# A change to a kernel

A Trainium2 kernel in raw Bass for eight cores. Each change is traced through the code before it is run; then its result is given, and at the end why.

## The inputs

From the reference program:

~~~python
D_MODEL = 1024
BATCH = 1
SEQ = 1024
DEPTH = 1
GMLP_WIDTH = D_MODEL
GMLP_GROUPS = 8
GMLP_GROUP_DIM = GMLP_WIDTH // GMLP_GROUPS
GMLP_CHUNK = 128
HGRN_HEADS = 8
HGRN_DK = 128
HGRN_DV = D_MODEL // HGRN_HEADS
HGRN_KEY_WIDTH = HGRN_HEADS * HGRN_DK
HGRN_VAL_WIDTH = HGRN_HEADS * HGRN_DV
HGRN_CHUNK = 64
HGRN_SCALE = HGRN_DK ** -0.5
N_BRANCHES = 2
D_FF = -(-(8 * D_MODEL) // (3 * 256)) * 256
IN_SIZES = (GMLP_WIDTH, GMLP_WIDTH, HGRN_KEY_WIDTH, HGRN_KEY_WIDTH,
            HGRN_VAL_WIDTH, HGRN_VAL_WIDTH, D_MODEL, D_MODEL)
IN_WIDTH = sum(IN_SIZES)
NORM_EPS = 1e-6
kernel_name = "gmlp_hgrn2_gated_hybrid_block"
_drawn_inputs = setup_inputs
def setup_inputs(seed: int = 0) -> dict:
    key = jax.random.key(seed)
    ks = jax.random.split(key, 16)
    f32 = jnp.float32
    def normal(k, shape, scale):
        return jax.random.normal(k, shape, f32) * scale
    return {
        "x": normal(ks[0], (BATCH, SEQ, D_MODEL), 1.0),
        "norm_mix_g": 1.0 + normal(ks[1], (DEPTH, D_MODEL), 0.05),
        "w_in": normal(ks[2], (DEPTH, D_MODEL, IN_WIDTH), D_MODEL ** -0.5),
        "gmlp_ln_g": 1.0 + normal(ks[3], (DEPTH, GMLP_WIDTH), 0.05),
        "gmlp_ln_b": normal(ks[4], (DEPTH, GMLP_WIDTH), 0.02),
        "gmlp_w_s": normal(ks[5], (DEPTH, GMLP_GROUPS, GMLP_CHUNK, GMLP_CHUNK), GMLP_CHUNK ** -0.5),
        "gmlp_b_s": 1.0 + normal(ks[6], (DEPTH, GMLP_GROUPS, GMLP_CHUNK), 0.1),
        "hgrn_lb_table": normal(ks[7], (DEPTH + 1, HGRN_KEY_WIDTH), 0.5),
        "hgrn_norm_g": 1.0 + normal(ks[8], (DEPTH, HGRN_DV * HGRN_HEADS), 0.05),
        "w_branch_a": normal(ks[9], (DEPTH, GMLP_WIDTH, D_MODEL), GMLP_WIDTH ** -0.5),
        "w_branch_b": normal(ks[10], (DEPTH, HGRN_VAL_WIDTH, D_MODEL), HGRN_VAL_WIDTH ** -0.5),
        "w_out": normal(ks[11], (DEPTH, D_MODEL, D_MODEL), D_MODEL ** -0.5),
        "norm_ffn_g": 1.0 + normal(ks[12], (DEPTH, D_MODEL), 0.05),
        "w_gate_up": normal(ks[13], (DEPTH, D_MODEL, 2 * D_FF), D_MODEL ** -0.5),
        "w_down": normal(ks[14], (DEPTH, D_FF, D_MODEL), D_FF ** -0.5),
        "norm_final_g": 1.0 + normal(ks[15], (D_MODEL,), 0.05),
    }
def setup_inputs(seed=0):
    import zlib
    import numpy as np
    out = dict(_drawn_inputs(seed))
    spreads = {}
    factors = {'gmlp_ln_g': 4.974,
     'gmlp_ln_b': 24.535,
     'hgrn_norm_g': 3.755,
     'gmlp_b_s': 2.959,
     'norm_ffn_g': 2.784}
    for name, (base, spread) in spreads.items():
        noise = np.random.default_rng([zlib.crc32(name.encode()), seed]).standard_normal(out[name].shape)
        drawn = base * np.exp(spread * noise) if base else spread * noise
        out[name] = __import__('jax').numpy.asarray(drawn.astype(out[name].dtype))
    for name, factor in factors.items():
        out[name] = (out[name] * factor).astype(out[name].dtype)
    return out
~~~

## The kernel

This version passes the check below. Parts that the changes do not touch are left out, as marked.

~~~python
from contextlib import ExitStack
import concourse.bass as bass
from concourse import mybir
F32 = mybir.dt.float32
F32R = mybir.dt.float32r
I32 = mybir.dt.int32
ACT = mybir.ActivationFunctionType
ALU = mybir.AluOpType
AX = mybir.AxisListType
P = 128
CORES = 8
T = 1024
# ... lines 13 to 15 left out
D = 1024
KC = D // P
H = 512
# ... lines 19 to 21 left out
D_FF = -(-(8 * D) // (3 * 256)) * 256
FC = D_FF // P
NGU = -(-D_FF // H)
GU_LAST = D_FF - (NGU - 1) * H
# ... lines 26 to 28 left out
UNITS = (["V0"] + [f"F{h}" for h in range(HEADS)] + ["q", "g", "ga", "v", "u", "gb", "V1", "wa", "wb", "wo"]
         + [f"gu{j}" for j in range(NGU)] + ["down"])
OWN_UNITS = ("q", "g", "ga", "v", "u", "gb")
LATE_UNITS = UNITS[UNITS.index("wa"):]
def tiles_of(unit):
# ... lines 34 to 37 left out
    if unit == "down":
        return FC
# ... lines 40 to 42 left out
PAIRS = {
    "wb": [(0, 0), (0, 1), (1, 0), (0, 2), (0, 3), (1, 1), (1, 2), (1, 3)],
    "wo": [(0, 0), (0, 1), (1, 0), (0, 2), (0, 3), (1, 1), (1, 2), (1, 3)],
    "down": [(0, pair) for pair in range(FC // 2 - 1)] + [(1, pair) for pair in range(4)] + [(0, FC // 2 - 1)]
    + [(1, pair) for pair in range(4, FC // 2)],
}
LEFT_DOWN = PAIRS["down"].index((0, FC // 2 - 1))
def pieces(unit, s):
    if unit in PAIRS:
        half, pair = PAIRS[unit][s]
        return [(2 * pair, 0, H, half), (2 * pair + 1, H, H, half)]
    if unit == f"gu{NGU - 1}":
        w = GU_LAST
        return [(k, 2 * w * i + w * half, w, half) for i, k in enumerate((2 * s, 2 * s + 1)) for half in (0, 1)]
    return [(s, H * half, H, half) for half in (0, 1)]
def steps_of(unit, first=0, last=None):
# ... lines 59 to 66 left out
STEPS = (
# ... lines 68 to 73 left out
    + [step for unit in ["wa", "wb", "wo"] + [f"gu{j}" for j in range(NGU)] + ["down"] for step in steps_of(unit)])
def act_steps(j):
    after = UNITS[UNITS.index(f"gu{j}") + 1]
    n = tiles_of(after)
    return [(after, 0), (after, 6), (after, 7)] if n > 7 else [(after, 0), ("down", 1), ("down", 2)]
# ... lines 79 to 94 left out
def done(unit, last=None):
    return DONE[TILE[unit, tiles_of(unit) - 1 if last is None else last]]
# ... lines 97 to 113 left out
    before, had, placed = {}, {}, {}
# ... lines 115 to 124 left out
        before[s] = load
# ... lines 126 to 152 left out
def build(nc, x_t, x_own, w_stream, vectors, rows, final_row, w_spatial, rms_row, out):
    with ExitStack() as ctx:
# ... lines 155 to 164 left out
        ones, ident, causal = sb("ones", [P, P]), sb("ident", [P, P]), sb("causal", [P, P])
# ... lines 166 to 187 left out
        x1_hi, x1_lo, silu0, silu1, act0, act1 = overlay(
            ("x1_hi", [P, KC, P], F32R), ("x1_lo", [P, KC, P], F32R),
            ("silu0", [P, H], F32), ("silu1", [P, H], F32), ("act0", [P, H], F32), ("act1", [P, H], F32))
        raw += overlay(*[(f"x_apart{i}", [P, D], F32) for i in range(KC - X_APART)])
        values = sb("values", [P, KC, H])
        squares_tail = v_norm
        ssq, squares0, squares1 = overlay(("ssq", [P, T], F32), ("squares0", [P, T], F32), ("squares1", [P, T], F32))
        rms_ve, rms_t = squares0, squares1
        m_hi, m_lo, resid = overlay(("m_hi", [P, KC, P], F32R), ("m_lo", [P, KC, P], F32R), ("resid", [P, D], F32))
        k_tok = sb("k_tok", [P, HB, NPC, P])
        act_hi, act_lo = overlay(("act_hi", [P, FC, P], F32R), ("act_lo", [P, FC, P], F32R))
# ... lines 199 to 208 left out
        (final_g,) = overlay(("final_g", [P, D], F32))
# ... lines 210 to 214 left out
        gained = s_gate
# ... lines 216 to 223 left out
        proj = [ctx.enter_context(nc.psum_tensor(f"proj{i}", [P, 2 * H], F32)) for i in range(2)]
        ps_a = ctx.enter_context(nc.psum_tensor("ps_a", [P, 2 * H], F32))
        ps_b = ctx.enter_context(nc.psum_tensor("ps_b", [P, 2 * H], F32))
# ... lines 227 to 231 left out
        w_hi_ready, w_lo_ready, tiles_done = sem("w_hi_ready"), sem("w_lo_ready"), sem("tiles_done")
# ... lines 233 to 260 left out
        x1_ready, x1_turned, x1_hi_ready, x1_lo_ready = (
            sem("x1_ready"), sem("x1_turned"), sem("x1_hi_ready"), sem("x1_lo_ready"))
        silu_ready, act_ready, act_turned, act_hi_ready, act_lo_ready = (
            sem("silu_ready"), sem("act_ready"), sem("act_turned"), sem("act_hi_ready"), sem("act_lo_ready"))
        ms_ready, x2_ready, x2_squared = sem("ms_ready"), sem("x2_ready"), sem("x2_squared")
        x2_gained, fin_step, fin_guess, left_ready, right_ready = (
            sem("x2_gained"), sem("fin_step"), sem("fin_guess"), sem("left_ready"), sem("right_ready"))
# ... lines 268 to 272 left out
        def halved(ap, b):
            return ap[:, H * b:H * b + H]
        def heads_of(b):
            return slice(HB * b, HB * b + HB)
        def v_bank(c):
            return halved([proj[0], ps_a, ps_b, proj[1]][c // 2], c % 2)
        def proj_of(unit):
            if unit[0] == "F":
                return ps_b if unit == "F1" else proj[1]
            return proj[LATE_UNITS.index(unit) % 2 if unit in LATE_UNITS else 0]
        def wait_ended(engine, half, c):
            at = V_ENDS[half].index(c)
            if at < KC - 1:
                engine.wait_ge(v_bank_done, (KC - 1) * half + at + 1)
            else:
                engine.wait_ge(tiles_done, done(f"V{half}"))
# ... lines 289 to 292 left out
        def act_bank(j):
            return halved([ps_a, ps_b][j // 2 % 2], j % 2)
        def block_width(j):
            return GU_LAST if j == NGU - 1 else H
        @block.sync
        def _(sp):
            for kind, t in STREAM:
                if kind == "x0":
                    sp.dma_start(halved(raw[RAW_PLACE["x", 0][0]], t), halved(x_t[:, 0, :], t)).then_inc(x0_loaded[t], 16)
                    continue
                if kind == "w0":
                    sp.dma_start(halved(raw[raw_slot(0)], t), halved(w_stream[0], t)).then_inc(w0_loaded[t], 16)
# ... lines 305 to 309 left out
                elif before:
                    sp.wait_ge(tiles_done, DONE[before[1]])
                elif slot in LATE_RAW:
                    sp.wait_ge(tiles_done, done("V1", LATE_RAW[slot]))
                sp.dma_start(raw[slot][:], x_t[:, t, :] if kind == "x" else w_stream[t]).then_inc(raw_loaded[slot], 16)
            sp.wait_ge(right_ready, 1)
            sp.dma_start(out[:, LEFT:D], gained[:, LEFT:D]).then_inc(out_stored, 16)
            sp.wait_ge(left_ready, 1)
            sp.dma_start(out[:, 0:LEFT], gained[:, 0:LEFT]).then_inc(out_stored, 16)
            sp.wait_ge(out_stored, 32)
        @block.gpsimd
        def _(pool):
# ... lines 322 to 324 left out
            nc.gpsimd.memset(ident[:], 0.0).then_inc(pool_const, 1)
            nc.gpsimd.memset(causal[:], 1.0).then_inc(pool_const, 1)
            pool.wait_ge(pool_const, 2)
            nc.gpsimd.affine_select(out=ident[:], in_=ident[:], compare_op=ALU.not_equal, fill=1.0, base=0,
# ... lines 329 to 353 left out
            pool.dma_start(resid[:], x_own).then_inc(late_loaded, 16)
            pool.dma_start(final_g[:], final_row.broadcast_to([P, D])).then_inc(late_loaded, 16)
        @block.scalar
        def _(act):
            def split_hi(t):
# ... lines 359 to 361 left out
                if before:
                    act.wait_ge(tiles_done, DONE[before[1]])
                elif h in LATE_HI:
                    act.wait_ge(tiles_done, done("V1", LATE_HI[h]))
                nc.scalar.copy(w_hi[h][:], raw[slot][:]).then_inc(w_hi_ready, 1)
            def split_w0(b):
                act.wait_ge(w0_loaded[b], 16)
                nc.scalar.copy(halved(w_hi[hi_slot(0)], b), halved(raw[raw_slot(0)], b)).then_inc(w0_hi_ready, 1)
            def split_x0(b):
                act.wait_ge(x0_loaded[b], 16)
                nc.scalar.activation(halved(h_hi[:, 0, :], b), halved(raw[RAW_PLACE["x", 0][0]], b), ACT.Copy,
# ... lines 373 to 378 left out
            def square_x(k):
                if k >= 3:
                    act.wait_ge(ssq_step, k - 2)
                nc.scalar.activation((squares_of(k) if k else ssq)[:], raw[RAW_PLACE["x", k][0]][:], ACT.Square
# ... lines 383 to 386 left out
            def read_values(half):
                if half:
# ... lines 389 to 392 left out
                for c in READ_ACT[half]:
                    wait_ended(act, half, c)
                    if half == 0 and c == 0:
# ... lines 396 to 404 left out
            def read_own(unit, out, func, scale):
                act.wait_ge(tiles_done, done(unit))
# ... lines 407 to 411 left out
                nc.scalar.activation(out, proj_of(unit)[:], func, scale=scale).then_inc(own_read, 1)
            def keep_state(b):
# ... lines 414 to 416 left out
                nc.scalar.copy(state[:], by_head(halved(ps_b, 0))).then_inc(state_ready, 1)
# ... lines 418 to 436 left out
            def square_o(b):
                act.wait_ge(o_done, b + 1)
                act.wait_ge(cum_ready, b + 1)
                nc.scalar.activation(o_sq[:], by_head(halved(ps_b, 0)), ACT.Square).then_inc(o_sq_ready, 1)
# ... lines 441 to 449 left out
            def silu_block(j):
                unit, w = f"gu{j}", block_width(j)
                act.wait_ge(tiles_done, done(unit))
# ... lines 453 to 455 left out
                nc.scalar.activation([silu0, silu1][j % 2][:, 0:w], proj_of(unit)[:, 0:w], ACT.Silu,
# ... lines 457 to 460 left out
            act.dma_start(halved(raw[raw_slot(0)], 0), halved(w_stream[0], 0)).then_inc(w0_loaded[0], 16)
# ... lines 462 to 480 left out
            for i, (unit, s) in enumerate(STEPS):
# ... lines 482 to 511 left out
                elif at == ("wa", 7):
                    act.wait_ge(ya_ready, 1)
                    split_turned(o_hi[1][:], halved(ps_b, 1), o_turned, 2, o_hi_ready)
                elif at == ("wb", 6):
                    split_turned(m_hi[:, 0:4, :], halved(ps_a, 0), m_turned, 1, m_hi_ready)
                elif at == ("wo", 0):
                    split_turned(m_hi[:, 4:8, :], halved(ps_a, 1), m_turned, 2, m_hi_ready)
                elif at == ("wo", 5):
                    split_x1(0)
                elif at == ("gu0", 1):
                    split_x1(1)
                elif at == ("gu0", 7):
                    guess(R_FFN, small_r[:, 0:1], small_ve[:, 0:1])
                for j in range(NGU):
                    if at == act_steps(j)[0]:
                        silu_block(j)
                    if at == act_steps(j)[2]:
                        split_act(j)
                for t in SPLITS_AT[i]:
                    split_hi(t)
                if at == ("F1", 1):
                    sigmoid_f(0)
                elif at == ("q", 1):
                    sigmoid_f(1)
                elif at == ("g", 2):
                    sigmoid_f(2)
                elif at == ("g", 3):
                    act.wait_ge(q_turned, 1)
                    nc.scalar.copy(qry[:], by_head(ps_b[:])).then_inc(qry_ready, 1)
                elif at == ("ga", 1):
                    sigmoid_f(3)
                elif at == ("ga", 4):
                    log_f(0)
                elif at == ("ga", 6):
                    exps(0)
                elif at == ("v", 0):
                    keep_state(0)
                elif at == ("v", 1):
                    copy_cross(0)
                    sigmoid_f(4)
                elif at == ("v", 4):
                    square_o(0)
                elif at == ("v", 5):
                    guess(R_HEADS[0], small_r[:], small_ve[:])
                elif at == ("F5", 7):
                    split_turned(o_hi[0][:], halved(ps_b, 1), o_turned, 1, o_hi_ready)
                elif at == ("u", 1):
                    sigmoid_f(5)
                elif at == ("u", 2):
                    guess(R_LN, small_r[:, 0:1], small_ve[:, 0:1])
                elif at == ("gb", 1):
                    sigmoid_f(6)
                elif at == ("gb", 6):
                    split_turned(a_hi[:], ps_b[:], a_turned, 1, a_hi_ready)
                elif at == ("V1", 0):
                    sigmoid_f(7)
                elif at == ("V1", 2):
                    log_f(1)
                elif at == ("V1", 4):
# ... lines 571 to 580 stand in the diff
            nc.scalar.activation(small_r[:, 0:1], x2_sums[:, 1:2], ACT.Abs_reciprocal_sqrt, scale=1.0 / D,
                                 bias=small_t[:, 1:2]).then_inc(fin_guess, 1)
            act.wait_ge(fin_step, 5)
            act.wait_ge(x2_gained, 1)
            nc.scalar.activation(gained[:, 0:LEFT], gained[:, 0:LEFT], ACT.Copy, scale=small_r[:, 1:2]
                                 ).then_inc(left_ready, 1)
        @block.vector
        def _(dve):
            def split_lo(t):
                hi, lo, src = w_hi[hi_slot(t)], w_lo(t), raw[raw_slot(t)]
                dve.wait_ge(w_hi_ready, t)
                nc.vector.tensor_tensor(lo[:], src[:], f32(hi[:]), ALU.subtract).then_inc(w_lo_ready, 1)
            def split_w0(b):
                hi, lo, src = (halved(a, b) for a in (w_hi[hi_slot(0)], w_lo(0), raw[raw_slot(0)]))
                dve.wait_ge(w0_hi_ready, b + 1)
                nc.vector.tensor_tensor(lo, src, f32(hi), ALU.subtract).then_inc(w0_lo_ready, 1)
            def split_x0(b):
                dve.wait_ge(h_hi_ready, b + 1)
                nc.vector.scalar_tensor_tensor(out=halved(h_lo[:, 0, :], b), in0=halved(raw[RAW_PLACE["x", 0][0]], b),
                                               scalar=vecs[:, V_MIX, 0:1], in1=f32(halved(h_hi[:, 0, :], b)),
                                               op0=ALU.mult, op1=ALU.subtract).then_inc(h_lo_ready, 1)
            def split_x(k):
                dve.wait_ge(h_hi_ready, k + 2)
                nc.vector.scalar_tensor_tensor(out=h_lo[:, k, :], in0=raw[RAW_PLACE["x", k][0]][:],
                                               scalar=vecs[:, V_MIX, k:k + 1], in1=f32(h_hi[:, k, :]),
                                               op0=ALU.mult, op1=ALU.subtract).then_inc(h_lo_ready, 1)
            def add_squares(k):
                dve.wait_ge(sq_ready, k + 1)
                if k > 1:
                    dve.wait_ge(ssq_step, k - 1)
                nc.vector.tensor_tensor(ssq[:], ssq[:], squares_of(k)[:], ALU.add).then_inc(ssq_step, 1)
            def refine(n, r, ve, tmp):
                dve.wait_ge(root_guess, n + 1)
                nc.vector.tensor_tensor(tmp, r, r, ALU.mult).then_inc(root_step, 1)
                dve.wait_ge(root_step, 4 * n + 2)
                nc.vector.scalar_tensor_tensor(out=tmp, in0=ve, scalar=-0.5, in1=tmp, op0=ALU.mult, op1=ALU.mult
                                               ).then_inc(root_step, 1)
                dve.wait_ge(root_step, 4 * n + 3)
                nc.vector.scalar_tensor_tensor(out=r, in0=tmp, scalar=1.5, in1=r, op0=ALU.add, op1=ALU.mult
                                               ).then_inc(root_step, 1)
                dve.wait_ge(root_step, 4 * n + 4)
            def lower_bounds():
                dve.wait_ge(vec_loaded, 16)
                nc.vector.tensor_tensor(lb_tmp[:, 0, :], vecs[:, V_LB0, :], vecs[:, V_LB1, :], ALU.max
                                        ).then_inc(lb_step, 1)
                dve.wait_ge(lb_step, 1)
                nc.vector.tensor_tensor(lb_tmp[:, 1:3, :], vecs[:, V_LB0:V_LB1 + 1, :],
                                        lb_tmp[:, 0:1, :].broadcast_to([P, 2, KC]), ALU.subtract).then_inc(lb_step, 1)
            def lower_bounds_end():
                dve.wait_ge(lb_exp, 1)
                nc.vector.tensor_tensor(lb_tmp[:, 3, :], lb_tmp[:, 1, :], lb_tmp[:, 2, :], ALU.add).then_inc(lb_step, 1)
# ... lines 632 to 636 left out
                nc.vector.tensor_scalar(one_minus_lb[:], lb[:], -1.0, 1.0, ALU.mult, ALU.add).then_inc(lb_step, 1)
                dve.wait_ge(lb_step, 6)
            def read_values(half):
                if half:
# ... lines 641 to 644 left out
                for c in READ_DVE[half]:
                    wait_ended(dve, half, c)
                    nc.vector.tensor_copy(values[:, c, :], v_bank(c)).then_inc(v_read_dve, 1)
            def mean_squares():
                dve.wait_ge(row_done, 1)
                nc.vector.tensor_scalar(rms_ve[:], ps_a[:], 1.0 / D, EPS, ALU.mult, ALU.add).then_inc(row_step, 1)
            def first_norm():
# ... lines 652 to 657 left out
                nc.vector.scalar_tensor_tensor(out=inv_rms[:], in0=rms_t[:], scalar=1.5, in1=inv_rms[:],
                                               op0=ALU.add, op1=ALU.mult).then_inc(row_step, 1)
# ... lines 660 to 662 left out
            def scale_f(h):
                dve.wait_ge(tiles_done, done(f"F{h}"))
# ... lines 665 to 668 left out
                nc.vector.tensor_tensor(fgt[h % 2][:], proj_of(f"F{h}")[:], inv_rms[:], ALU.mult).then_inc(f_scaled, 1)
# ... lines 670 to 672 left out
            def forget_gates(h):
                f = fgt[h % 2]
                dve.wait_ge(f_sig, h + 1)
                nc.vector.tensor_scalar(f_own[:, h, :], f[:, 0:OWN], one_minus_lb[:, h:h + 1], lb[:, h:h + 1],
                                        ALU.mult, ALU.add).then_inc(f_own_ready, 1)
                nc.vector.tensor_scalar(f[:, OWN:T], f[:, OWN:T], one_minus_lb[:, h:h + 1], lb[:, h:h + 1],
                                        ALU.mult, ALU.add).then_inc(f_ready, 1)
            def forget_keys(h):
# ... lines 681 to 686 left out
                nc.vector.tensor_tensor_scan(decay[:, 1:1 + PAST], f[:, OWN:T], zero[:].broadcast_to([P, PAST]), 1.0,
                                             ALU.mult, ALU.add).then_inc(decay_ready, 1)
# ... lines 689 to 704 left out
            def ln_stats():
                dve.wait_ge(own_read, OWN_UNITS.index("v") + 1)
                for b in range(2):
                    nc.vector.bn_stats(stats[:, b, :], halved(v_norm, b)).then_inc(bn_step, 1)
# ... lines 709 to 711 left out
                nc.vector.tensor_scalar(small_ve[:, 0:1], mean_var[:, 1:2], EPS, None, ALU.add).then_inc(root_step, 1)
            def ln_apply():
# ... lines 714 to 719 left out
                nc.vector.scalar_tensor_tensor(out=v_norm[:], in0=v_norm[:], scalar=small_r[:, 0:1], in1=ln_b[:],
                                               op0=ALU.mult, op1=ALU.add).then_inc(z_ready, 1)
            def add_spatial_bias():
                dve.wait_ge(mixed_done, 1)
                dve.wait_ge(ln_step, 1)
                nc.vector.tensor_tensor(by_head(mixed[:]), by_head(ps_b[:]),
                                        vecs[:, V_BS, :, None].broadcast_to([P, KC, P]), ALU.add).then_inc(mix_ready, 1)
# ... lines 727 to 730 left out
            def split_turned(out, bank, hi, hi_ready, count, ready):
                dve.wait_ge(hi_ready, count)
                nc.vector.tensor_tensor(out, by_head(bank), f32(hi), ALU.subtract).then_inc(ready, 1)
            def split_x1(b):
                dve.wait_ge(x1_hi_ready, b + 1)
                for c in range(4 * b, 4 * b + 4):
                    last = nc.vector.scalar_tensor_tensor(out=x1_lo[:, c, :], in0=ps_b[:, P * c:P * c + P],
# ... lines 738 to 742 left out
            def own_sums(b):
# ... lines 744 to 748 left out
                nc.vector.tensor_scalar(key[:], f_own[:, heads_of(b), :], -1.0, 1.0, ALU.mult, ALU.add
# ... lines 750 to 753 left out
                nc.vector.tensor_tensor_scan(cum[:].rearrange(flat), keep[:].rearrange(flat), logf[:].rearrange(flat),
                                             0.0, ALU.mult, ALU.add).then_inc(cum_ready, 1)
# ... lines 756 to 779 left out
            def own_scores(b):
# ... lines 781 to 784 left out
                nc.vector.copy_predicated(scores[:], causal[:].bitcast(I32)[:, None, :].broadcast_to([P, HB, P]),
                                          by_head(halved(ps_b, 1))).then_inc(diag_ready, 1)
            def head_norm(b):
# ... lines 788 to 792 left out
                nc.vector.tensor_tensor(o_tok[:], by_head(halved(ps_b, 0)), by_head(halved(s_gate, b)), ALU.mult
                                        ).then_inc(o_gated, 1)
                nc.vector.tensor_reduce(small_t[:], o_sq[:], AX.X, ALU.add).then_inc(o_sum, 1)
                dve.wait_ge(o_sum, b + 1)
                nc.vector.tensor_scalar(small_ve[:], small_t[:], 1.0 / P, EPS, ALU.mult, ALU.add).then_inc(root_step, 1)
# ... lines 798 to 802 left out
            def gate_ya():
                dve.wait_ge(tiles_done, done("wa"))
                dve.wait_ge(own_read, OWN_UNITS.index("ga") + 1)
                nc.vector.tensor_tensor(ya_gated[:], proj_of("wa")[:], gate_a[:], ALU.mult).then_inc(ya_ready, 1)
            def merge(b):
                dve.wait_ge(tiles_done, done("wb") - (0 if b else 3))
                dve.wait_ge(own_read, OWN_UNITS.index("gb") + 1)
                nc.vector.tensor_tensor(halved(gate_b, b), halved(proj_of("wb"), b), halved(gate_b, b), ALU.mult
                                        ).then_inc(yb_ready, 1)
                dve.wait_ge(yb_ready, b + 1)
                dve.wait_ge(ya_ready, 1)
                nc.vector.tensor_tensor(halved(gate_b, b), halved(gate_b, b), halved(ya_gated, b), ALU.add
                                        ).then_inc(m_ready, 1)
            def add_residual(b):
                dve.wait_ge(tiles_done, done("wo") - (0 if b else 3))
                dve.wait_ge(late_loaded, 32)
                nc.vector.tensor_tensor(halved(resid, b), halved(proj_of("wo"), b), halved(resid, b), ALU.add
                                        ).then_inc(x1_ready, 1)
            def row_stats(b):
                dve.wait_ge(x1_ready, b + 1)
                nc.vector.bn_stats(stats[:, b, :], halved(resid, b)).then_inc(bn_step, 1)
            def row_mean_square():
                dve.wait_ge(bn_step, 5)
                nc.vector.bn_aggr(mean_var[:], stats[:].rearrange("p a b -> p (a b)")).then_inc(bn_step, 1)
                dve.wait_ge(bn_step, 6)
                nc.vector.scalar_tensor_tensor(out=small_t[:, 0:1], in0=mean_var[:, 0:1], scalar=mean_var[:, 0:1],
                                               in1=mean_var[:, 1:2], op0=ALU.mult, op1=ALU.add).then_inc(ms_ready, 1)
                dve.wait_ge(ms_ready, 1)
                nc.vector.tensor_scalar(small_ve[:, 0:1], small_t[:, 0:1], EPS, None, ALU.add).then_inc(root_step, 1)
            def ffn_norm():
                refine_to = small_r[:, 0:1]
                dve.wait_ge(root_guess, R_FFN + 1)
                nc.vector.tensor_tensor(small_t[:, 0:1], refine_to, refine_to, ALU.mult).then_inc(root_step, 1)
                dve.wait_ge(root_step, 4 * R_FFN + 2)
                nc.vector.scalar_tensor_tensor(out=small_t[:, 0:1], in0=small_ve[:, 0:1], scalar=-0.5,
                                               in1=small_t[:, 0:1], op0=ALU.mult, op1=ALU.mult).then_inc(root_step, 1)
                dve.wait_ge(root_step, 4 * R_FFN + 3)
                nc.vector.scalar_tensor_tensor(out=inv_ffn[:], in0=small_t[:, 0:1], scalar=1.5, in1=refine_to,
                                               op0=ALU.add, op1=ALU.mult).then_inc(root_step, 1)
                dve.wait_ge(root_step, 4 * R_FFN + 4)
            def hidden(j):
                unit, w = f"gu{j}", block_width(j)
                dve.wait_ge(silu_ready, j + 1)
                if j >= 2:
                    dve.wait_ge(act_turned, j - 1)
                nc.vector.scalar_tensor_tensor(out=[act0, act1][j % 2][:, 0:w], in0=proj_of(unit)[:, H:H + w],
                                               scalar=inv_ffn[:], in1=[silu0, silu1][j % 2][:, 0:w],
                                               op0=ALU.mult, op1=ALU.mult).then_inc(act_ready, 1)
            def split_act(j):
                n = block_width(j) // P
# ... lines 853 to 866 stand in the diff
                                        ).then_inc(fin_step, 1)
            def final_norm():
                rest, ve = small_t[:, 1:2], small_ve[:, 0:1]
                guessed, root, tmp = small_r[:, 0:1], small_r[:, 1:2], small_t[:, 0:1]
                dve.wait_ge(x2_squared, 2)
                dve.wait_ge(fin_step, 1)
                nc.vector.tensor_scalar(ve, x2_sums[:, 1:2], 1.0 / D, rest, ALU.mult, ALU.add).then_inc(fin_step, 1)
                dve.wait_ge(fin_step, 2)
                dve.wait_ge(fin_guess, 1)
                nc.vector.scalar_tensor_tensor(out=tmp, in0=guessed, scalar=ve, in1=guessed, op0=ALU.mult, op1=ALU.mult
                                               ).then_inc(fin_step, 1)
                dve.wait_ge(fin_step, 3)
                nc.vector.tensor_scalar(tmp, tmp, -0.5, 1.5, ALU.mult, ALU.add).then_inc(fin_step, 1)
                dve.wait_ge(fin_step, 4)
                nc.vector.tensor_tensor(root, guessed, tmp, ALU.mult).then_inc(fin_step, 1)
                dve.wait_ge(x2_gained, 2)
                nc.vector.tensor_scalar(gained[:, LEFT:D], gained[:, LEFT:D], tmp, guessed, ALU.mult, ALU.mult
                                        ).then_inc(right_ready, 1)
            lower_bounds()
            for kind, t in FIRST_SPLITS:
                if kind == "w0":
                    split_w0(t)
                elif kind == "x0":
                    split_x0(t)
                elif kind == "x":
                    split_x(t)
                    if t > 1:
                        add_squares(t - 1)
                else:
                    split_lo(t)
                if (kind, t) == ("x", 3):
                    lower_bounds_end()
            add_squares(KC - 1)
            for i, (unit, s) in enumerate(STEPS):
                at = (unit, s)
                ahead = STEPS[min(i + BEHIND, len(STEPS) - 1)]
                if at == ("F0", 0):
                    read_values(0)
                elif at == ("F0", 2):
                    mean_squares()
                elif at == ("F1", 0):
                    scale_f(0)
                elif at == ("q", 0):
                    scale_f(1)
                elif at == ("g", 0):
                    scale_f(2)
                elif at == ("ga", 0):
                    scale_f(3)
                elif at == ("v", 0):
# ... lines 916 to 931 left out
                elif at == ("wa", 6):
                    split_turned(o_lo[1][:], halved(ps_b, 1), o_hi[1][:], o_hi_ready, 2, o_lo_ready)
                elif at == ("wb", 1):
                    merge(0)
                elif at == ("wb", 3):
                    split_turned(m_lo[:, 0:4, :], halved(ps_a, 0), m_hi[:, 0:4, :], m_hi_ready, 1, m_lo_ready)
                    merge(1)
                elif at == ("wb", 5):
                    split_turned(m_lo[:, 4:8, :], halved(ps_a, 1), m_hi[:, 4:8, :], m_hi_ready, 2, m_lo_ready)
# ... lines 941 to 982 left out
                elif at == ("ga", 2):
                    forget_gates(3)
                elif at == ("F4", 1):
                    forget_keys(3)
                elif at == ("ga", 4):
                    own_sums(0)
                elif at == ("ga", 6):
                    keys_by_token(3)
                elif at == ("ga", 7):
                    own_keys(0)
                elif at == ("v", 1):
                    own_scores(0)
                elif at == ("v", 2):
                    forget_gates(4)
                elif at == ("F5", 1):
                    forget_keys(4)
                elif at == ("v", 4):
                    head_norm(0)
                elif at == ("v", 6):
                    head_norm_end(0)
                elif at == ("F5", 5):
                    keys_by_token(4)
                elif at == ("u", 0):
                    split_turned(o_lo[0][:], halved(ps_b, 1), o_hi[0][:], o_hi_ready, 1, o_lo_ready)
                elif at == ("u", 1):
                    ln_stats()
                elif at == ("u", 3):
                    ln_apply()
                elif at == ("u", 4):
                    forget_gates(5)
                elif at == ("F6", 3):
                    forget_keys(5)
                elif at == ("F6", 7):
                    keys_by_token(5)
                elif at == ("gb", 1):
                    add_spatial_bias()
                elif at == ("gb", 2):
                    gate_u()
                elif at == ("gb", 3):
                    forget_gates(6)
                elif at == ("F7", 2):
                    forget_keys(6)
                elif at == ("F7", 5):
                    split_turned(a_lo[:], ps_b[:], a_hi[:], a_hi_ready, 1, a_lo_ready)
                elif at == ("F7", 7):
                    keys_by_token(6)
                elif at == ("V1", 0):
                    forget(7)
                elif at == ("V1", 3):
                    own_sums(1)
# ... lines 1033 to 1042 stand in the diff
        def _(pe):
            def wait_tile(t):
                pe.wait_ge(w_hi_ready, t)
                pe.wait_ge(w_lo_ready, t)
            def wait_v_read(half, c):
                by_act = c in READ_ACT[half]
                order = (READ_ACT if by_act else READ_DVE)
                pe.wait_ge(v_read_act if by_act else v_read_dve, (len(order[0]) if half else 0) + order[half].index(c) + 1)
            def value_step(half, k):
                t = TILE[f"V{half}", k // 2]
                if half or k > 1:
                    wait_tile(t)
                else:
                    pe.wait_ge(w0_hi_ready, k + 1)
                    pe.wait_ge(w0_lo_ready, k + 1)
                if half == 0:
                    pe.wait_ge(h_hi_ready, k + 2)
                    if k > 1:
                        pe.wait_ge(h_lo_ready, k + 2)
                hi, lo = w_hi[hi_slot(t)], w_lo(t)
                chunks = [(c, slice(P * c, P * c + P)) for c in range(KC)]
                w = slice(H * (k % 2), H * (k % 2) + H)
                def product(c, k):
                    if k == 0:
                        wait_bank(c)
                    tok = chunks[c][1]
                    nc.tensor.matmul(v_bank(c), h_hi[:, k, tok], hi[:, w], start=(k == 0), stop=False)
                    nc.tensor.matmul(v_bank(c), h_hi[:, k, tok], lo[:, w], start=False, stop=False)
                    return nc.tensor.matmul(v_bank(c), h_lo[:, k, tok], hi[:, w], start=False, stop=(k == KC - 1))
                def wait_bank(c):
                    if c == 0:
                        pe.wait_ge(own_read, len(OWN_UNITS))
                    elif c == 2:
                        pe.wait_ge(k_tok_ready, 7)
                    elif c == 4:
                        pe.wait_ge(a_lo_ready, 1)
                    elif c == 6:
                        pe.wait_ge(f_scaled, HEADS)
                order = V_ENDS[half]
                if half == 0 and k == 1:
                    for c, tok in chunks:
                        nc.tensor.matmul(v_bank(c), h_hi[:, k, tok], hi[:, w], start=False, stop=False)
                    for c, tok in chunks:
                        nc.tensor.matmul(v_bank(c), h_hi[:, k, tok], lo[:, w], start=False, stop=False)
                    pe.wait_ge(h_lo_ready, k + 2)
                    for c, tok in chunks:
                        last = nc.tensor.matmul(v_bank(c), h_lo[:, k, tok], hi[:, w], start=False, stop=False)
                    last.then_inc(tiles_done, 1)
                    return
                for c in order if k == KC - 1 else range(KC):
# ... lines 1093 to 1095 left out
                if k % 2:
                    last.then_inc(tiles_done, 1)
            def first_values():
                hi, lo = w_hi[hi_slot(0)][:, 0:H], w_lo(0)[:, 0:H]
                pe.wait_ge(w0_hi_ready, 1)
                for b in range(2):
                    chunks = [(c, slice(P * c, P * c + P)) for c in range(4 * b, 4 * b + 4)]
                    pe.wait_ge(h_hi_ready, b + 1)
                    for c, tok in chunks:
                        nc.tensor.matmul(v_bank(c), h_hi[:, 0, tok], hi, start=True, stop=False)
# ... lines 1106 to 1109 left out
                    for c, tok in chunks:
                        nc.tensor.matmul(v_bank(c), h_lo[:, 0, tok], hi, start=False, stop=False)
            def wait_free(unit):
                after_values = {"F0": (0, (6, 7)), "F1": (0, (4, 5)), "q": (0, (0, 1)), "wa": (1, (0, 1)), "wb": (1, (6, 7))}
                if unit in after_values:
                    half, chunks = after_values[unit]
                    for c in chunks:
                        wait_v_read(half, c)
# ... lines 1118 to 1123 left out
                elif unit == "wo":
                    pe.wait_ge(ya_ready, 1)
                elif unit == "gu0":
                    pe.wait_ge(yb_ready, 2)
                elif unit == "gu1":
                    pe.wait_ge(x1_ready, 2)
                elif unit in LATE_UNITS:
                    pe.wait_ge(act_ready, int(LATE_UNITS[LATE_UNITS.index(unit) - 2][2:]) + 1)
            def forget_step(h, k):
                t = TILE[f"F{h}", 0]
                if k == 0:
                    wait_tile(t)
                    wait_free(f"F{h}")
                out, ws = proj_of(f"F{h}"), slice(P * k, P * k + P)
                hi, lo = w_hi[hi_slot(t)][:, ws], w_lo(t)[:, ws]
                for b in range(2):
                    nc.tensor.matmul(halved(out, b), hi, halved(h_hi[:, k, :], b), start=(k == 0), stop=False)
                for b in range(2):
                    nc.tensor.matmul(halved(out, b), hi, halved(h_lo[:, k, :], b), start=False, stop=False)
                for b in range(2):
                    last = nc.tensor.matmul(halved(out, b), lo, halved(h_hi[:, k, :], b), start=False,
                                            stop=(k == KC - 1))
                if k == KC - 1:
                    last.then_inc(tiles_done, 1)
            def wait_input(unit, k):
                if unit == "wa" and k == 0:
                    pe.wait_ge(a_hi_ready, 1)
                    pe.wait_ge(a_lo_ready, 1)
                elif unit == "wb" and k % 4 == 0:
                    pe.wait_ge(o_hi_ready, k // 4 + 1)
                    pe.wait_ge(o_lo_ready, k // 4 + 1)
                elif unit == "wo" and k % 4 == 0:
                    pe.wait_ge(m_hi_ready, k // 4 + 1)
                    pe.wait_ge(m_lo_ready, k // 4 + 1)
                elif unit == "gu0" and k % 4 == 0:
                    pe.wait_ge(x1_hi_ready, k // 4 + 1)
                    pe.wait_ge(x1_lo_ready, k // 4 + 1)
                elif unit == "down" and k % 4 == 0:
                    pe.wait_ge(act_hi_ready, k // 4 + 1)
                    pe.wait_ge(act_lo_ready, k // 4 + 1)
            def stationary(unit, k):
                if unit in ("wa", "wb", "wo", "down") or unit[:2] == "gu":
                    if unit == "wb":
                        return o_hi[k // HB][:, k % HB, :], o_lo[k // HB][:, k % HB, :]
                    hi, lo = {"wa": (a_hi, a_lo), "wo": (m_hi, m_lo), "down": (act_hi, act_lo)}.get(unit, (x1_hi, x1_lo))
                    return hi[:, k, :], lo[:, k, :]
                return h_hi[:, k, 0:OWN], h_lo[:, k, 0:OWN]
            def own_tile(unit, s):
                t = TILE[unit, s]
                wait_tile(t)
# ... lines 1174 to 1179 stand in the diff
                for k in sorted({p[0] for p in parts}):
                    wait_input(unit, k)
# ... lines 1182 to 1188 stand in the diff
                        last = nc.tensor.matmul(out[:, H * half:H * half + w], b, hi[:, c:c + w], start=False,
                                                stop=(k == last_k))
                last.then_inc(tiles_done, 1)
            def sum_squares():
                pe.wait_ge(const_ready, 4)
                pe.wait_ge(ssq_step, KC - 1)
                wait_v_read(0, 2)
                wait_v_read(0, 3)
                for b in range(2):
                    last = nc.tensor.matmul(halved(ps_a, b), ones[:], halved(ssq, b), start=True, stop=True)
                last.then_inc(row_done, 1)
            def turn_keys(h):
                pe.wait_ge(k_ready, h + 1)
                if h == 0:
                    pe.wait_ge(row_step, 1)
                elif h == 7:
                    wait_v_read(1, 2)
                    wait_v_read(1, 3)
                else:
                    pe.wait_ge(k_tok_ready, h)
                    if h == HB:
                        pe.wait_ge(cross_ready, 1)
                for c in range(NPC):
                    last = nc.tensor.transpose(ps_a[:, P * c:P * c + P],
                                               fgt[h % 2][:, OWN + P * c:OWN + P * c + P], ident[:])
                last.then_inc(k_turned, 1)
            def add_state(b):
                pe.wait_ge(k_tok_ready, HB * b + HB)
                for c in range(KC):
                    wait_v_read(b, c)
                if b == 0:
                    pe.wait_ge(qry_ready, 1)
                for i in range(HB):
                    for c in range(NPC):
                        last = nc.tensor.matmul(ps_b[:, P * i:P * i + P], k_tok[:, i, c, :],
                                                values[:, 1 + c, P * i:P * i + P], start=(c == 0), stop=(c == NPC - 1))
                last.then_inc(ds_done, 1)
            def mix():
                pe.wait_ge(z_ready, 1)
                pe.wait_ge(const_ready, 6)
                pe.wait_ge(o_lo_ready, 1)
                for g in range(KC):
                    gs = slice(P * g, P * g + P)
                    last = nc.tensor.matmul(ps_b[:, gs], spatial[:, gs], v_norm[:, gs], start=True, stop=True)
                last.then_inc(mixed_done, 1)
            def turn(out, src, count, done):
                for c in range(count):
                    cs = slice(P * c, P * c + P)
                    last = nc.tensor.transpose(out[:, cs], src[:, cs], ident[:])
                last.then_inc(done, 1)
            def own_scores(b):
# ... lines 1240 to 1246 left out
                for i in range(HB):
                    last = nc.tensor.matmul(ps_b[:, H + P * i:H + P * i + P], k_mid[:, i, :], q_mid[:, i, :],
# ... lines 1249 to 1265 left out
            def turn_o(b):
                pe.wait_ge(o_ready, b + 1)
                pe.wait_ge(diag_ready, b + 1)
                turn(halved(ps_b, 1), o_tok[:].rearrange("p h n -> p (h n)"), HB, o_turned)
            def turn_merged(b):
                pe.wait_ge(m_ready, b + 1)
                pe.wait_ge(cross_ready, 2)
                turn(halved(ps_a, b), halved(gate_b, b), 4, m_turned)
            def turn_x1(b):
                pe.wait_ge(x1_ready, b + 1)
                pe.wait_ge(o_gated, 2)
                pe.wait_ge(o_lo_ready, 2)
                turn(halved(ps_b, b), halved(resid, b), 4, x1_turned)
# ... lines 1279 to 1354 left out
def kernel(x, norm_mix_g, w_in, gmlp_ln_g, gmlp_ln_b, gmlp_w_s, gmlp_b_s, hgrn_lb_table, hgrn_norm_g,
# ... lines 1356 to 1361 left out
    source = {"v": v, "u": u, "q": q, "g": g, "ga": ga, "gb": gb, "wb": np.asarray(w_branch_b)[0],
              "wa": np.asarray(w_branch_a)[0], "wo": np.asarray(w_out)[0], "down": np.asarray(w_down)[0]}
    stream = np.zeros((N_TILES, P, D), np.float32)
    for unit in UNITS:
        for s in range(tiles_of(unit)):
            tile = stream[TILE[unit, s]]
            if unit[0] == "V":
                cols = slice(H * int(unit[1:]), H * int(unit[1:]) + H)
                for n in range(2):
                    tile[:, H * n:H * n + H] = i[P * (2 * s + n):P * (2 * s + n) + P, cols]
# ... lines 1372 to 1374 left out
            else:
                for k, c, w, half in pieces(unit, s):
                    rows = slice(P * k, P * k + P)
                    if unit[:2] == "gu":
                        at = H * int(unit[2:])
                        tile[:, c:c + w] = [gate, up][half][rows, at:at + w]
                    else:
                        tile[:, c:c + w] = source[unit][rows, H * half:H * half + w]
# ... lines 1383 to 1408 left out
~~~

## The check

Each version is built for the chip and then run in the instruction-level simulator with its race detector on. The run must end, and the outputs must be finite and agree with the reference within bounds. A version can fail by a data race, a semaphore race, a deadlock, NaN or inf, wrong values, a read of memory that it has not written, or a refusal by the build. The simulator fills memory that was never written with NaN and refuses most reads of bytes that still belong to an earlier tile.

## Change 1, to the kernel above

~~~diff
--- before.py
+++ after.py
@@ -571,10 +571,12 @@
                     exps(1)
             nc.scalar.activation(warm[:], ones[:, 0:1], ACT.Abs_reciprocal_sqrt)
             for b in range(2):
-                act.wait_ge(x2_ready, b + 1)
                 if b:
+                    act.wait_ge(tiles_done, done("down"))
                     act.wait_ge(x2_squared, b)
-                nc.scalar.activation(halved(squares_tail, b), halved(resid, b), ACT.Square,
+                else:
+                    act.wait_ge(x2_ready, 1)
+                nc.scalar.activation(halved(squares_tail, b), halved(proj_of("down") if b else resid, b), ACT.Square,
                                      accum_out=x2_sums[:, b:b + 1]).then_inc(x2_squared, 1)
             act.wait_ge(x2_squared, 2)
             act.wait_ge(fin_step, 1)
@@ -853,14 +855,18 @@
                 ks = slice(4 * j, 4 * j + n)
                 split_turned(act_lo[:, ks, :], act_bank(j)[:, 0:n * P], act_hi[:, ks, :], act_hi_ready, j + 1,
                              act_lo_ready)
-            def add_ffn(b):
-                dve.wait_ge(tiles_done, done("down", FC - 1 if b else LEFT_DOWN))
-                nc.vector.tensor_tensor(halved(resid, b), halved(proj_of("down"), b), halved(resid, b), ALU.add
+            def add_ffn():
+                dve.wait_ge(tiles_done, done("down", LEFT_DOWN))
+                nc.vector.tensor_tensor(halved(resid, 0), halved(proj_of("down"), 0), halved(resid, 0), ALU.add
                                         ).then_inc(x2_ready, 1)
             def gain(b):
-                dve.wait_ge(x2_ready, b + 1)
-                nc.vector.tensor_tensor(halved(gained, b), halved(resid, b), halved(final_g, b), ALU.mult
-                                        ).then_inc(x2_gained, 1)
+                if b:
+                    dve.wait_ge(tiles_done, done("down"))
+                    dve.wait_ge(x2_squared, 2)
+                else:
+                    dve.wait_ge(x2_ready, 1)
+                nc.vector.tensor_tensor(halved(gained, b), halved(proj_of("down") if b else resid, b),
+                                        halved(final_g, b), ALU.mult).then_inc(x2_gained, 1)
             def first_half_sum():
                 dve.wait_ge(x2_squared, 1)
                 nc.vector.tensor_scalar(small_t[:, 1:2], x2_sums[:, 0:1], 1.0 / D, EPS, ALU.mult, ALU.add
@@ -1033,10 +1039,9 @@
                 elif at == ("V1", 5):
                     own_keys(1)
                 elif at == ("down", LEFT_DOWN + 1):
-                    add_ffn(0)
+                    add_ffn()
                     gain(0)
             first_half_sum()
-            add_ffn(1)
             gain(1)
             final_norm()
         @block.tensor
@@ -1174,6 +1179,9 @@
                 if s == 0:
                     wait_free(unit)
                 out = proj_of(unit)
+                if unit == "down" and s == 0:
+                    pe.wait_ge(x1_ready, 2)
+                    nc.tensor.matmul(halved(out, 1), ident[:], halved(resid, 1), start=True, stop=False)
                 hi, lo = w_hi[hi_slot(t)], w_lo(t)
                 parts = pieces(unit, s)
                 last_k = FC - 1 if unit == "down" else KC - 1
@@ -1182,7 +1190,7 @@
                     a, b = stationary(unit, k)
                     mine = [p[1:] for p in parts if p[0] == k]
                     for c, w, half in mine:
-                        nc.tensor.matmul(out[:, H * half:H * half + w], a, hi[:, c:c + w], start=(k == 0), stop=False)
+                        nc.tensor.matmul(out[:, H * half:H * half + w], a, hi[:, c:c + w], start=(k == 0 and not (unit == "down" and half == 1)), stop=False)
                     for c, w, half in mine:
                         nc.tensor.matmul(out[:, H * half:H * half + w], a, lo[:, c:c + w], start=False, stop=False)
                     for c, w, half in mine:
~~~

### Trace

**Step 1. The hunks.**
- Scalar tail: for `b == 1`, the square waits on `tiles_done` and `x2_squared` and reads `halved(proj_of("down"), 1)` in PSUM, no longer `resid`. For `b == 0` it still waits `x2_ready` 1 and reads `resid`.
- Vector definitions: `add_ffn` handles half 0 only, and `x2_ready` now ends at 1. `gain(1)` reads PSUM half 1 after `tiles_done` and `x2_squared` 2.
- Vector tail: `add_ffn(1)` is gone.
- Tensor `own_tile`: at `("down", 0)` there is a new `x1_ready` wait and a matmul of `ident` with `resid` half 1 into half 1, `start=True`.
- Tensor loop: `start` is dropped for half 1 of `down` at `k == 0`.

**Step 2. Which PSUM is `down`?** D_FF = 11 * 256 = 2816, so FC = 22, NGU = 6 and GU_LAST = 256. LATE_UNITS is wa, wb, wo, gu0 to gu5, down, which puts `down` at index 9, in `proj[1]`. That tensor is [128, 1024] fp32, 4 KiB per partition, so halves 0 and 1 fill one 2 KiB bank each. gu4 (index 7) used the same tensor before, and gu5 (index 8) uses `proj[0]`.

**Step 3. Is the bank free when the new matmul writes it?** `wait_free(unit)` runs just above at `s == 0`. For `down` its last branch is `act_ready >= int("4") + 1 = 5`. `hidden(4)` gives the fifth increment after reading `proj[1][:, H:H+w]`, and `hidden(4)` itself waited `silu_ready` 5, which covers the silu read of half 0. Both readers of gu4 have finished. The silu of gu5, which runs during `down`, touches `proj[0]`. The new write has no conflicting reader.

**Step 4. Are the inputs of the new matmul ready and legal?** The moving operand is `resid` half 1, fp32 [128, 512]. Its writers are the load (`late_loaded`) and `add_residual(1)`, whose `then_inc(x1_ready, 1)` is the second increment. `pe.wait_ge(x1_ready, 2)` covers this. Only two increments exist, one for each `b`, so the value 2 is unambiguous. `ident` is fp32 [128, 128] and is already the operand of `turn_x1` and `turn_merged`. In the left-out Pool lines its completion cannot be read, but the tensor queue has passed `const_ready` 4 in `sum_squares` and 6 in `mix`, and has turned data with `ident` many times since.

The shape and dtypes match `ones` times `halved(ssq, b)`, a legal fp32 matmul with 512 columns. The output fills exactly one bank. `ident.T @ resid` is `resid`, row for row, so tokens stay on partitions as in `stationary("down", k)`, which puts the tokens on the output partitions.

**Step 5. Do the accumulation flags hold?** PAIRS["down"] has (0,0) to (0,9) at s = 0 to 9, (1,0) to (1,3) at s = 10 to 13, (0,10) at s = 14, and (1,4) to (1,10) at s = 15 to 21. LEFT_DOWN is 14.

First trip, s = 0: the identity matmul sets the bits of the half 1 bank. Then k = 0, half 0 has `start=(True and not False)`, clearing only the half 0 bank. As the Trainium skill's PSUM page has it, `first_mm` clears the bank that holds the output, so half 1 keeps its bits.

Middle trip, s = 10: k = 0, half 1 now has `start=False`, so it adds onto `resid`. A `start=True` left here would have dropped the residual; the new condition prevents that.

Last trip, s = 21: k = 20 and 21; `stop=(k == last_k)` with last_k = 21 ends half 1. Half 0 ended at s = 14. For wb, wo and the gu units the added condition is False, so `start=(k == 0)` is unchanged.

Fp32 and fp32r matmuls mix in one group. Accumulation is fp32 in PSUM either way, and the Trainium skill states no rule against such mixing. The kernel's fp32r operands are all split into hi and lo, while `resid` goes through as plain fp32, so no reduced fp32r rounding applies to it.

**Step 6. Does the early read of `resid` race with a write?** After `x1_ready` 2, `resid` is written only by `add_ffn()`, in half 0, columns 0 to 511. The new matmul reads columns 512 to 1023. `row_stats(1)` and `turn_x1(1)` are reads. The removed `add_ffn(1)` was the only later printed writer of half 1. `resid` shares an overlay call with `m_hi` and `m_lo`, but side by side, and the old code needed `resid` for longer.

**Step 7. Half 0 on the vector side.** At ("down", 15), `add_ffn()` waits `done("down", 14)`, then reads `proj[1]` half 0 while the tensor engine writes half 1 at s = 15 to 21. These are different banks. `gain(0)` waits `x2_ready` 1, and the scalar engine waits the same value before squaring `resid` half 0. Both then only read. No printed wait for `x2_ready` 2 remains.

**Step 8. Can the two PSUM readers of half 1 collide?** Two engines reading one bank is a collision by the PSUM page, reads included. The scalar square waits `done("down")` and `x2_squared` 1, and increments to 2 on completion. `gain(1)` waits `tiles_done` and `x2_squared` 2 before it reads the bank. That wait orders the vector read after the scalar read. Both follow the last matmul, since matmuls complete in order and the last one of tile 21 carries the increment.

**Step 9. Do the waits form a cycle?** Vector: `first_half_sum` needs `x2_squared` 1, then `gain(1)` needs 2. Scalar: b = 0 needs `x2_ready` 1, given earlier at ("down", 15); b = 1 needs `x2_squared` 1 and `tiles_done`. It waits `fin_step` 1 only after both squares, and `first_half_sum` gives that before `gain(1)`. `final_norm` then needs `fin_guess`, which the scalar engine gives without waiting for `gain(1)`. On the tensor engine, `x1_ready` 2 was already waited for at gu1. No cycle.

**Step 10. Legality and final values.** `gain(1)` has one PSUM input and one SBUF input, `final_g`, so there is a single PSUM tensor. The product is (x1 + ffn) * g, as before. Its earlier `late_loaded` 32 wait, in `add_residual`, covers `final_g` as it did. The scalar Square reads fp32 PSUM and writes `v_norm` half 1 in SBUF, with the sum to `x2_sums[:, 1:2]`. `final_norm` waits `x2_gained` 2 before scaling the right part; the scalar engine's left part waits `x2_gained` 1 and `fin_step` 5. LEFT is in lines left out, and these waits are unchanged.

**Step 11. Weighing.** No fault was found in the printed lines. The riskiest new access is the pair of reads of `proj[1]` half 1 by scalar and vector, closed by `dve.wait_ge(x2_squared, 2)`. Next is the seeded accumulation, closed by the separate banks and the dropped `start`. What remains open is an unseen builder rule about mixing fp32 with fp32r in one group. The forecast is a pass.

Verdict before the run: it passes the check (chance of passing: 90 in 100).

### Result

The version passed the check. It also gave the right result on a Trainium2 chip.

## Why change 1 passed

A near version failed with a data race:

~~~text
PsumBankConflict: PSUM bank conflict (core 0): Activation READ(proj1) and the earlier DVE READ(proj1) both use PSUM bank 3, partitions 0-31, and nothing orders them: the earlier instruction is DVE instruction #329 and engine Activation is only synchronized with DVE instructions through #326.
Prior Instruction I-1780 : DVE TensorTensor wait:S[tiles_done]>=154 out=[dt.float32@s_gate_set+512:[[1024, 128], [1, 512]]] in=[dt.float32@proj1_set+512:[[1024, 128], [1, 512]], dt.float32@final_g_set+512:[[1024, 128], [1, 512]]] op=AluOpType.mult  update:S[x2_gained]++1
[cut]
~~~

From that version to this one:

~~~diff
--- before.py
+++ after.py
@@ -863,4 +863,5 @@
                 if b:
                     dve.wait_ge(tiles_done, done("down"))
+                    dve.wait_ge(x2_squared, 2)
                 else:
                     dve.wait_ge(x2_ready, 1)
~~~

After the change two engines read the second half of `proj_of("down")`. The scalar engine squares it, and `gain(1)` on the vector engine multiplies it by `final_g`. Both wait for `tiles_done` at `done("down")`, so that wait alone releases both readers at the same moment. The PSUM page counts two engines on one bank and quadrant as a collision, reads included.

What keeps them apart is `dve.wait_ge(x2_squared, 2)`. The square of half 1 gives the second increment of `x2_squared` on completion, so the vector read starts only afterwards.

The near version lacked only that line. Its message names DVE instruction #329, which waits `tiles_done` >= 154, reads `proj1` at offset 512 together with `final_g`, and updates `x2_gained`: this is `gain(1)`. The other party is an Activation read of `proj1` in bank 3, which is ordered only after DVE instructions through #326. The printed part of the message gives no id for it, but the code leaves one candidate: after the last tile of `down` the only scalar-engine read of `proj[1]` is the Square of half 1.

The seeded sum also holds. The identity matmul starts the bank of half 1 after `pe.wait_ge(x1_ready, 2)`. The starting matmul of half 0 clears a different bank, and half 1 at `k == 0` no longer starts, so it adds onto `resid`.

The trace in hindsight. The forecast was right. Step 8 decided it: it asked whether the scalar and vector reads of half 1 can overlap and closed that with the `x2_squared` 2 wait, the very line the near version lacks. Step 5 closed the residual seed, and its recounted pair list holds, with `LEFT_DOWN` at 14 and 22 tiles.

Steps 4 and 10 leaned on left-out lines for the completion of `ident` and `LEFT`. The pass settles the doubt about fp32 and fp32r matmuls in one group for the build and simulator. The correct chip result, reported separately, settles it for the hardware in that run.

To carry over. When a change makes a second engine read a PSUM bank directly, check that a completion wait orders the two readers against each other, since a shared wait on the producing matmul orders neither.
